# A change to a kernel

A Trainium2 kernel in Tile for eight cores. Each change is traced through the code before it is run; then its result is given, and at the end why.

## The inputs

From the reference program:

~~~python
D_MODEL = 1024
BATCH = 1
SEQ = 1024
DEPTH = 1
HEAD_DIM = 64
A_HEADS = 8
A_KV = 2
A_REP = A_HEADS // A_KV
A_WINDOW = 128
A_BLOCK = 128
B_HEADS = 8
B_KV = 2
B_REP = B_HEADS // B_KV
CMP_LEN = 32
CMP_STRIDE = 16
CMP_HIDDEN = 256
SEL_BLOCK = 64
SEL_TOPN = 16
SEL_Q_CHUNK = 64
B_WINDOW = 512
B_WIN_BLOCK = 128
N_BUCKETS = 32
MAX_EXACT = 16
MAX_DIST = 128
TOTAL_HEADS = A_HEADS + B_HEADS
N_GROUPS = 4
EXPERTS_PER_GROUP = 8
N_EXPERTS = N_GROUPS * EXPERTS_PER_GROUP
TOP_K_IN_GROUP = 2
EXPERT_FF = 512
MOE_BLOCK = 128
RMS_EPS = 1e-5
NEG = -1e30
FORCE = 1e9
A_QW = A_HEADS * HEAD_DIM
A_KVW = A_KV * HEAD_DIM
B_QW = B_HEADS * HEAD_DIM
B_KVW = B_KV * HEAD_DIM
IN_SIZES = (A_QW, A_KVW, A_KVW, B_QW, B_KVW, B_KVW, B_KVW, B_KVW, B_KVW, B_KVW, 3 * B_HEADS, 2 * D_MODEL)
IN_COLS = sum(IN_SIZES)
kernel_name = "hybrid_swa_sink_nsa_hier_moe"
_drawn_inputs = setup_float32
def setup_float32(seed: int = 0) -> dict:
    key = jax.random.key(0)
    keys = iter(jax.random.split(key, 24))
    nrm = lambda shape, scale: jax.random.normal(next(keys), shape, jnp.float32) * scale
    L = DEPTH
    return {
        "x": nrm((BATCH, SEQ, D_MODEL), 1.0),
        "rel_bias": nrm((N_BUCKETS, TOTAL_HEADS), 0.5),
        "norm_mix": 1.0 + nrm((L, D_MODEL), 0.1),
        "w_in": nrm((L, D_MODEL, IN_COLS), D_MODEL ** -0.5),
        "a_sinks": nrm((L, A_HEADS), 0.5),
        "cmp_pos_k": nrm((L, CMP_LEN, HEAD_DIM), 0.5),
        "cmp_w1_k": nrm((L, CMP_LEN * HEAD_DIM, CMP_HIDDEN), (CMP_LEN * HEAD_DIM) ** -0.5),
        "cmp_w2_k": nrm((L, CMP_HIDDEN, HEAD_DIM), CMP_HIDDEN ** -0.5),
        "cmp_pos_v": nrm((L, CMP_LEN, HEAD_DIM), 0.5),
        "cmp_w1_v": nrm((L, CMP_LEN * HEAD_DIM, CMP_HIDDEN), (CMP_LEN * HEAD_DIM) ** -0.5),
        "cmp_w2_v": nrm((L, CMP_HIDDEN, HEAD_DIM), CMP_HIDDEN ** -0.5),
        "w_br_a": nrm((L, A_QW, D_MODEL), A_QW ** -0.5),
        "w_br_b": nrm((L, B_QW, D_MODEL), B_QW ** -0.5),
        "w_out": nrm((L, D_MODEL, D_MODEL), D_MODEL ** -0.5),
        "norm_ffn": 1.0 + nrm((L, D_MODEL), 0.1),
        "w_group": nrm((L, D_MODEL, N_GROUPS), D_MODEL ** -0.5),
        "b_group": nrm((L, N_GROUPS), 0.01),
        "w_expert": nrm((L, D_MODEL, N_EXPERTS), D_MODEL ** -0.5),
        "b_expert": nrm((L, N_EXPERTS), 0.01),
        "w1": nrm((L, N_EXPERTS, D_MODEL, EXPERT_FF), D_MODEL ** -0.5),
        "w3": nrm((L, N_EXPERTS, D_MODEL, EXPERT_FF), D_MODEL ** -0.5),
        "w2": nrm((L, N_EXPERTS, EXPERT_FF, D_MODEL), EXPERT_FF ** -0.5),
        "norm_final": 1.0 + nrm((D_MODEL,), 0.1),
    }
def setup_float32(seed=0):
    import zlib
    import numpy as np
    out = dict(_drawn_inputs(seed))
    spreads = {}
    factors = {'a_sinks': 6.97, 'b_group': 3.968, 'b_expert': 4.384}
    for name, (base, spread) in spreads.items():
        noise = np.random.default_rng([zlib.crc32(name.encode()), seed]).standard_normal(out[name].shape)
        drawn = base * np.exp(spread * noise) if base else spread * noise
        out[name] = __import__('jax').numpy.asarray(drawn.astype(out[name].dtype))
    for name, factor in factors.items():
        out[name] = (out[name] * factor).astype(out[name].dtype)
    return out
def setup_inputs():
    return {k: jnp.asarray(v).astype(jnp.bfloat16) for k, v in setup_float32(0).items()}
~~~

## The kernel

This version passes the check below. Parts that the changes do not touch are left out, as marked.

~~~python
import math
import ml_dtypes
import numpy as np
import concourse.bass as bass
from concourse import mybir
from concourse.libnrt import PhysicalAddress, get_dma_mask_from_physical, logical_to_physical_core_id
BF = mybir.dt.bfloat16
F32 = mybir.dt.float32
I32 = mybir.dt.int32
U32 = mybir.dt.uint32
ALU = mybir.AluOpType
ACTF = mybir.ActivationFunctionType
AX = mybir.AxisListType
GROUPS = [list(range(8))]
NEG = -1e30
EPS = 1e-5
S = 1024
D = 1024
P = 128
DBG = False
CAP = 128
def input_shard_spec():
    ax = ("core_a", "core_b", "hbm")
    return {
        "w1": (None, ax, None, None),
        "w3": (None, ax, None, None),
        "w2": (None, ax, None, None),
    }
def _bf(a):
    return np.ascontiguousarray(np.asarray(a, np.float32).astype(ml_dtypes.bfloat16))
def _bucket(n):
    n = np.maximum(n, 0)
    nf = np.maximum(n, 1).astype(np.float32)
    large = 16 + (np.log(nf / np.float32(16)) / np.float32(math.log(8.0)) * 16).astype(np.int32)
    large = np.minimum(large, 31)
    return np.where(n < 16, n, large)
def _constants():
    c = {}
    c["ident"] = _bf(np.eye(128))
    c["flip"] = _bf(np.eye(128)[::-1])
    c["identf"] = np.eye(128, dtype=np.float32)
    n = np.arange(384) - 127
    oh = np.zeros((33, 2, 384), np.float32)
    for which, lim in ((0, 128), (1, 10**6)):
        ok = (n >= 0) & (n < lim)
        oh[_bucket(n)[ok], which, np.arange(384)[ok]] = 1.0
        oh[32, which, ~ok] = NEG
    full = np.concatenate([oh, oh[:, :, ::-1]], axis=1)
    c["dist"] = _bf(full.reshape(33, 4 * 384))
    k = np.arange(128)[:, None]
# ... lines 51 to 60 left out
    c["iota"] = np.tile(np.arange(128, dtype=np.float32), (128, 1))
    c["iotab"] = _bf(np.tile(np.arange(128), (128, 1)))
# ... lines 63 to 69 left out
def kernel(tc, ins, outs):
    nc = tc.nc
    V, A, G, T, Y = nc.vector, nc.scalar, nc.gpsimd, nc.tensor, nc.sync
# ... lines 73 to 78 left out
    def dump(name, ap):
        if DBG:
            t = nc.dram_tensor("dbg_" + name, list(ap.shape), ap.dtype)
            Y.dma_start(out=t.ap() if hasattr(t, "ap") and callable(t.ap) else t[:], in_=ap)
    def bcast_row(src_row, n):
        return src_row.partition_broadcast(P)
    from contextlib import ExitStack
    with ExitStack() as top:
# ... lines 87 to 98 left out
        E = mybir.EngineType
        ordered = top.enter_context(ExitStack())
        ordered.enter_context(tc.manual_schedule(engines={E.PE, E.Activation, E.DVE, E.Pool, E.SP}))
# ... lines 102 to 104 left out
        zt = hold.tile([P, D], BF, name="zt")
        V.memset(zt[:], 0.0)
        xts = [xp.tile([P, D], BF, name="xt", bufs=8) for _ in range(8)]
        def load_x(i):
            Y.dma_start(out=xts[i][:], in_=x[0, i * P:(i + 1) * P, :])
        ident = hold.tile([P, P], BF, name="ident")
        relh = cp.tile([33, 2], BF, name="relh")
        V.memset(relh[:], 1.0)
        distoh = cp.tile([33, 768], BF, name="distoh")
        wKV = ap_.tile([P, 8, 128], BF, name="wKV")
        wQ = ap_.tile([P, 8, 128], BF, name="wQ")
        wG = ap_.tile([P, 8, 3], BF, name="wG")
        gnorm = cp.tile([8, P], BF, name="gnorm")
        gcolf = cp.tile([P, 8], F32, name="gcolf")
        g8col = cp.tile([P, 8], F32, name="g8col")
        mhalf = hold.tile([P, 8], F32, name="mhalf")
        V.memset(mhalf[:], -0.5)
        mhalf2 = cp.tile([P, 1], F32, name="mhalf2")
        onesm = hold.tile([P, P], BF, name="onesm")
        V.memset(onesm[:], 1.0)
        wrb = hold.tile([P, 8, 40], BF, name="wrb")
        V.memset(wrb[:], 0.0)
        rb_b = hold.tile([P, 40], BF, name="rb_b")
        V.memset(rb_b[:], NEG)
        def wcols(w, c0, col, n):
            Y.dma_start(out=w[:, :, c0:c0 + n], in_=w_in[0, :, bass.ds(col, n)].rearrange("(k p) c -> p k c", p=P))
# ... lines 131 to 134 left out
        A.activation(out=mhalf2[:], in_=mhalf[:, 0:1], func=ACTF.Square)
# ... lines 136 to 144 left out
        identf = hold.tile([P, P], F32, name="identf")
# ... lines 146 to 148 left out
        br = cp.tile([2, 2, 384], BF, name="br")
        scr = nc.dram_tensor("bias_rows", [2, 384], BF)
# ... lines 151 to 154 left out
        ccol_b = cp.tile([P, 1], BF, name="ccol_b")
        sink_b = cp.tile([P, 1], BF, name="sink_b")
        Y.dma_start(out=ccol_b[:], in_=ins["rel_bias"][31, bass.ds(pid + 8, 1)].partition_broadcast(P))
        Y.dma_start(out=sink_b[:], in_=ins["a_sinks"][0, bass.ds(pid, 1)].partition_broadcast(P))
        flip = cp.tile([P, P], BF, name="flip")
        m4 = cp.tile([P, P], BF, name="m4")
        posn = cp.tile([32, 128], BF, name="posn")
        cw2k = cp.tile([P, 2, 64], BF, name="cw2k")
        cw2v = cp.tile([P, 2, 64], BF, name="cw2v")
        mc = cp.tile([P, 512], BF, name="mc")
# ... lines 165 to 171 left out
        xres = hp.tile([P, D], BF, name="xres")
        gffn = hold.tile([P, D], BF, name="gffn")
        gfin = hold.tile([P, D], BF, name="gfin")
        iota = hold.tile([P, P], F32, name="iota")
        iotab = hold.tile([P, P], BF, name="iotab")
        tri = hold.tile([P, P], BF, name="tri")
        tok = hold.tile([P, 8, 4, 5], BF, name="tok")
        slotc = hold.tile([P, 2], F32, name="slotc")
# ... lines 180 to 193 left out
        wmg = ap_.tile([P, 8, 256], BF, name="wmg")
        dgs = ap_.tile([P, 8, P], F32, name="dgs", tag="big1")
        part0 = nc.dram_tensor("moe_part0", [S + P, 512], BF)
        part1 = nc.dram_tensor("moe_part1", [S + P, 512], BF)
        hn_all = nc.dram_tensor("hn_all", [S, D], BF)
        w1s, w3s, w2s = {}, {}, {}
        nbank = [0]
        def bank(shape, dt):
            nbank[0] += 1
            if nbank[0] % 2:
                return psT.tile(shape, dt, name="st", tag="st")
            return psO.tile(shape, dt, name="ot", tag="ot")
        pw = psS.tile([P, 1024], F32, name="sp")
        def warm(n):
            for _ in range(n):
                T.matmul(pw[:, 0:512], lhsT=zt[:, 0:P], rhs=zt[:, 0:512], start=True, stop=True)
        xT = ap_.tile([P, 8, S], BF, name="xT", tag="big0")
        ss = ap_.tile([P, 8], F32, name="ss")
        rstd = ap_.tile([P, 8], F32, name="rstd")
        hrstd = ap_.tile([P, 8], F32, name="hrstd")
        rrow = ap_.tile([P, S], F32, name="rrow")
        rps = psS.tile([P, 1024], F32, name="sp")
        onesf = cp.tile([P, P], F32, name="onesf")
        V.memset(onesf[:], 1.0)
        junk2 = hold.tile([P, D], BF, name="junk2")
        junk3 = gffn
        def square(i):
            A.activation(out=junk2[:], in_=xts[i][:], func=ACTF.Square, scale=1.0 / 32.0, accum_out=ss[:, i:i + 1])
        def square_v(i):
            V.scalar_tensor_tensor(out=junk3[:], in0=xts[i][:], scalar=1.0 / 1024.0, in1=xts[i][:], op0=ALU.mult, op1=ALU.mult, accum_out=ss[:, i:i + 1])
        def root(i, n):
            V.tensor_scalar(out=rstd[:, i:i + n], in0=ss[:, i:i + n], scalar1=EPS, scalar2=None, op0=ALU.add)
            G.tensor_tensor(out=rstd[:, i:i + n], in0=rstd[:, i:i + n], in1=mhalf[:, 0:n], op=ALU.pow)
        def spread(i, eng):
            dg = dgs[:, i, :]
            eng.tensor_scalar(out=dg, in0=identf[:], scalar1=rstd[:, i:i + 1], scalar2=None, op0=ALU.mult)
            T.matmul(rps[:, i * P:(i + 1) * P], lhsT=onesf[:], rhs=dg, start=True, stop=True)
        tps = {}
        def turn(i):
            tps[i] = bank([P, 8, P], BF)
            for k in range(8):
                T.transpose(out=tps[i][:, k, :], in_=xts[i][:, k * P:(k + 1) * P], identity=ident[:])
        def keep(i, eng):
            (A.copy if eng is A else V.tensor_copy)(out=xT[:, :, i * P:(i + 1) * P], in_=tps[i][:])
        qA = ap_.tile([P, S], BF, name="qA")
        qB = ap_.tile([P, S], BF, name="qB")
        kA = ap_.tile([P, S], BF, name="kA")
        kS = ap_.tile([P, S], BF, name="kS")
        kW = ap_.tile([P, S], BF, name="kW")
        kcm = ap_.tile([64, 64], BF, name="kcm")
        vcm = ap_.tile([P, P], BF, name="vcm")
        V.memset(vcm[:], 0.0)
        vA = ap_.tile([P, 8, 64], BF, name="vA")
        vS = ap_.tile([P, 8, 64], BF, name="vS")
        vW = ap_.tile([P, 8, 64], BF, name="vW")
        gate = ap_.tile([P, 8, 3], F32, name="gate")
        kck = ap_.tile([P, S + 32], BF, name="kck")
        kcv = ap_.tile([P, S + 32], BF, name="kcv")
        pay = ap_.tile([P, 1024], BF, name="pay")
        recv = wp.tile([P, 8, 1024], BF, name="recv", tag="late")
        ccol = cp.tile([P, 1], F32, name="ccol")
        sinkc = cp.tile([P, 1], F32, name="sinkc")
        nsink = cp.tile([P, 1], F32, name="nsink")
        btile = cp.tile([P, 2, 256], BF, name="btile")
        hid = ap_.tile([P, 4, 64], BF, name="hid")
        V.memset(hid[:, :, 63:64], 0.0)
        def gain(w, c0, c1):
            G.tensor_tensor(out=w[:, :, c0:c1], in0=w[:, :, c0:c1], in1=(g8col if w is wQ else gcolf)[:].unsqueeze(2).to_broadcast([P, 8, c1 - c0]), op=ALU.mult)
        def project(h, w, pp=None, ks=range(8)):
            pp = bank([P, 512], F32) if pp is None else pp
            for k in ks:
                T.matmul(pp[:], lhsT=w[:, k, :], rhs=xT[:, k, h * 512:(h + 1) * 512], start=(k == 0), stop=(k == 7))
            return pp
        def keep_rows(dst, pp, lo, n, h):
            V.tensor_tensor(out=dst, in0=pp[lo:lo + n, :], in1=rrow[lo:lo + n, h * 512:(h + 1) * 512], op=ALU.mult)
        def project_t(h, w, m):
            pv = bank([P, 512], F32)
            for i in range(4):
                for k in range(8):
                    T.matmul(pv[:, i * m:i * m + m], lhsT=xT[:, k, (4 * h + i) * P:(4 * h + i + 1) * P], rhs=w[:, k, :], start=(k == 0), stop=(k == 7))
            return pv[:, 0:4 * m].rearrange("p (i c) -> p i c", c=m)
        def keep_t(dst, pv, h, m):
            V.tensor_tensor(out=dst, in0=pv, in1=rstd[:, 4 * h:4 * h + 4].unsqueeze(2).to_broadcast([P, 4, m]), op=ALU.mult)
# ... lines 277 to 285 left out
        T.transpose(out=gp[:], in_=gnorm[:], identity=ident[0:8, 0:8])
        V.tensor_copy(out=gcolf[:], in_=gp[:])
        keep(1, V)
        V.tensor_scalar(out=g8col[:], in0=gcolf[:], scalar1=0.125, scalar2=None, op0=ALU.mult)
# ... lines 290 to 326 left out
        A.copy(out=rrow[:, 0:512], in_=rps[:, 0:512])
        A.copy(out=rrow[:, 512:1024], in_=rps[:, 512:1024])
# ... lines 329 to 342 left out
        def release(dst, src):
            G.tensor_copy(out=dst, in_=src)
        cw1 = ap_.tile([P, 2, 16, 256], BF, name="cw1", tag="big1")
# ... lines 346 to 357 left out
        V.tensor_scalar(out=hrstd[:], in0=rstd[:], scalar1=0.5, scalar2=None, op0=ALU.mult)
        V.tensor_copy(out=ccol[:], in_=ccol_b[:])
        V.tensor_copy(out=sinkc[:], in_=sink_b[:])
        V.tensor_scalar(out=nsink[:], in0=sinkc[:], scalar1=-1.0, scalar2=None, op0=ALU.mult)
        V.tensor_scalar(out=qB[64:65, :], in0=kS[64:65, :], scalar1=ccol[64:65, :], scalar2=None, op0=ALU.mult)
        A.activation(out=gate[:], in_=gate[:], func=ACTF.Tanh, scale=0.5)
        V.tensor_scalar(out=gate[:], in0=gate[:], scalar1=1.0, scalar2=0.5, op0=ALU.add, op1=ALU.mult)
        pt = bank([P, 512], BF)
        T.transpose(out=pt[:, 0:32], in_=posn[:], identity=ident[0:32, 0:32])
# ... lines 367 to 369 left out
        mgs = hp.tile([P, 8, 256], BF, name="mgs", tag="mgs")
        tg = hp.tile([P, 2048], BF, name="tg")
        def merge_gate(c):
            pg = bank([P, 512], F32)
            for ii in range(2):
                for k in range(8):
                    T.matmul(pg[:, ii * 256:(ii + 1) * 256], lhsT=xT[:, k, (2 * c + ii) * P:(2 * c + ii + 1) * P], rhs=wmg[:, k, :], start=(k == 0), stop=(k == 7))
            for ii in range(2):
                A.activation(out=mgs[:, 2 * c + ii, :], in_=pg[:, ii * 256:(ii + 1) * 256], func=ACTF.Tanh, scale=hrstd[:, 2 * c + ii:2 * c + ii + 1])
# ... lines 379 to 382 left out
        for e in range(3):
            w1s[e] = wp.tile([P, 8, 512], BF, name=f"w1_{e}")
            w3s[e] = wp.tile([P, 8, 512], BF, name=f"w3_{e}")
        def load_w(e, which, src):
            t = (w1s, w2s, w3s)[which - 1][e]
            release(t[0:1, 0, 0:1], src)
            Y.dma_start(out=t[:, :, :], in_=ins[f"w{which}"][0, e].rearrange("(k p) f -> p k f", p=P))
# ... lines 390 to 393 left out
        def slot(kd):
            return bass.ds(grp * 4 + kd, 1)
        def turn_values(kd, v):
            pt = psT.tile([P, 8, 64], BF, name="st", tag="st")
            for i in range(8):
                T.transpose(out=pt[:, i, :], in_=recv[0:64, slot(kd), i * P:(i + 1) * P], identity=ident[0:64, 0:64])
            V.tensor_copy(out=v[:], in_=pt[:])
        csl = slot(1)
        V.tensor_copy(out=kA[0:64, :], in_=recv[64:128, slot(0), :])
        A.copy(out=kck[0:64, 0:1024], in_=recv[64:128, csl, :])
        V.tensor_copy(out=kck[64:128, 0:1023], in_=recv[64:128, csl, 1:1024])
        V.tensor_copy(out=kcv[0:64, 0:1024], in_=recv[0:64, csl, :])
        V.tensor_copy(out=kcv[64:128, 0:1023], in_=recv[0:64, csl, 1:1024])
        G.tensor_copy(out=kS[0:64, :], in_=recv[64:128, slot(2), :])
        G.tensor_copy(out=kW[0:64, :], in_=recv[64:128, slot(3), :])
        w2p = wp.tile([P, 2, 4, D], BF, name="w2p", tag="late")
        w2s[0], w2s[1] = w2p[:, 0], w2p[:, 1]
        osend = hp.tile([P, 8, P], BF, name="osend")
        orecv = hp.tile([P, 2, 8, 64], BF, name="orecv")
        den = ap_.tile([P, 8, 3], F32, name="den")
        neg = ap_.tile([P, 8, 3], F32, name="neg")
        denA = ap_.tile([P, 8], F32, name="denA")
        negA = ap_.tile([P, 8], F32, name="negA")
        es_a = ap_.tile([P, 8], F32, name="es_a")
        def near(sp, c, n, i, q, k, hh):
            b0 = i + 1 - n // P
            T.matmul(sp[:, c:c + n], lhsT=flip[:], rhs=btile[:, hh, 256 - n:256], start=True, stop=False)
            T.matmul(sp[:, c:c + n], lhsT=q[0:64, i * P:(i + 1) * P], rhs=k[0:64, b0 * P:b0 * P + n], start=False, stop=True)
        oA = psO.tile([P, 8, 64], F32, name="ot", tag="ot")
        def a_scores(g):
            sp = psS.tile([P, 1024], F32, name="sp")
# ... lines 425 to 434 left out
            pr = pTp.tile([P, 1024], BF, name="prc", bufs=2)
# ... lines 436 to 440 left out
        def a_values(g, pr):
            pt = psT.tile([P, 8, P], BF, name="st", tag="st")
            lo = 0 if g else 1
            for b in range(lo, 8):
                T.transpose(out=pt[:, b, :], in_=pr[:, b * P:(b + 1) * P], identity=ident[:])
            pT = pTp.tile([P, 8, P], BF, name="pT", bufs=3)
            V.tensor_copy(out=pT[:, lo:8], in_=pt[:, lo:8])
            for ii in range(4):
                i = 4 * g + ii
                if i:
                    T.matmul(oA[:, i, :], lhsT=pT[:, 2 * ii, :], rhs=vA[:, i - 1, :], start=True, stop=False)
                T.matmul(oA[:, i, :], lhsT=pT[:, 2 * ii + 1, :], rhs=vA[:, i, :], start=(i == 0), stop=True)
        def a_end():
            A.activation(out=es_a[:], in_=negA[:], func=ACTF.Exp, bias=sinkc[:])
            V.tensor_tensor(out=denA[:], in0=denA[:], in1=es_a[:], op=ALU.add)
            V.reciprocal(out=denA[:], in_=denA[:])
            V.tensor_tensor(out=osend[:, :, 0:64], in0=oA[:], in1=denA[:].unsqueeze(2).to_broadcast([P, 8, 64]), op=ALU.mult)
        xh = ap_.tile([P, 4, 63], F32, name="xh")
        x2 = ap_.tile([P, 4, 63], F32, name="x2")
        bcol = ap_.tile([P, 4], F32, name="bcol")
        phs = {}
        def compress(kv):
            t = kcv if kv else kck
            ph = phs[kv] = psT.tile([P, 2, 65], F32, name="st", tag="st")
            for m in range(2):
                for l in range(16):
                    T.matmul(ph[:, m, :], lhsT=cw1[:, kv, l, m * 128:(m + 1) * 128], rhs=t[:, 2 * l:2 * l + 1025:16],
                             start=(l == 0), stop=(l == 15), skip_group_check=True)
            c = slice(2 * kv, 2 * kv + 2)
            V.tensor_copy(out=bcol[:, c], in_=ph[:, :, 64])
            V.tensor_tensor(out=xh[:, c, :], in0=ph[:, :, 0:63], in1=bcol[:, c].unsqueeze(2).to_broadcast([P, 2, 63]), op=ALU.add)
        def gelu2():
            V.tensor_tensor(out=x2[:], in0=xh[:], in1=xh[:], op=ALU.mult)
            V.tensor_scalar(out=x2[:], in0=x2[:], scalar1=0.044715, scalar2=1.0, op0=ALU.mult, op1=ALU.add)
            V.tensor_tensor(out=x2[:], in0=x2[:], in1=xh[:], op=ALU.mult)
            A.activation(out=x2[:], in_=x2[:], func=ACTF.Tanh, scale=math.sqrt(2.0 / math.pi))
        def gelu2_end():
            V.scalar_tensor_tensor(out=hid[:, :, 0:63], in0=x2[:], scalar=1.0, in1=xh[:], op0=ALU.add, op1=ALU.mult)
            pk = psT.tile([P, 512], F32, name="st", tag="st")
            for m in range(2):
                T.matmul(pk[0:64, 0:64], lhsT=cw2k[:, m, :], rhs=hid[:, m, :], start=(m == 0), stop=(m == 1))
            for m in range(2):
                T.matmul(pk[0:64, 64:128], lhsT=hid[:, 2 + m, :], rhs=cw2v[:, m, :], start=(m == 0), stop=(m == 1))
            V.tensor_scalar(out=kcm[:], in0=pk[0:64, 0:64], scalar1=0.5, scalar2=None, op0=ALU.mult)
            for half in range(2):
                A.activation(out=vcm[half * 64:half * 64 + 64, half * 64:half * 64 + 64], in_=pk[0:64, 64:128], func=ACTF.Copy, scale=0.5)
        pcT = ap_.tile([P, 4, P], BF, name="pcT")
        sc = ap_.tile([P, 8, 64], F32, name="sc")
        pcs = ap_.tile([P, 8, 64], BF, name="pcs")
        def compressed_scores():
            sp = psS.tile([P, 1024], F32, name="sp")
            T.matmul(sp[:, 0:512], lhsT=ident[:], rhs=mc[:], start=True, stop=False, skip_group_check=True)
            for i in range(8):
                T.matmul(sp[:, i * 64:(i + 1) * 64], lhsT=qB[0:64, i * P:(i + 1) * P], rhs=kcm[:], start=False, stop=(i == 7), skip_group_check=True)
            s3 = sp[:, 0:512].rearrange("p (i n) -> p i n", n=64)
            V.tensor_reduce(out=neg[:, :, 0], in_=s3, axis=AX.X, op=ALU.max, negate=True)
            V.tensor_scalar(out=neg[:, :, 0], in0=neg[:, :, 0], scalar1=1e20, scalar2=None, op0=ALU.min)
            V.tensor_tensor(out=sc[:], in0=s3, in1=neg[:, :, 0:1].to_broadcast([P, 8, 64]), op=ALU.add)
            A.activation(out=pcs[:], in_=sc[:], func=ACTF.Exp)
        def compressed_turn():
            V.tensor_reduce(out=den[:, :, 0], in_=pcs[:], axis=AX.X, op=ALU.add)
            V.tensor_scalar(out=den[:, :, 0], in0=den[:, :, 0], scalar1=1e-30, scalar2=None, op0=ALU.max)
            pt = psT.tile([P, 4, P], BF, name="st", tag="st")
            for c in range(4):
                T.transpose(out=pt[:, c, :], in_=pcs[:, 2 * c:2 * c + 2, :].rearrange("p i n -> p (i n)"), identity=ident[:])
            A.copy(out=pcT[:], in_=pt[:])
        def score_mm(i, k, wb, edge):
            jlo = max(0, i - wb)
            sp = psS.tile([P, 1024], F32, name="sp")
# ... lines 510 to 525 left out
        def score_exp(i, spc, bi):
            sp, col, blocks = spc
            ng = neg[:, i, bi:bi + 1]
            V.tensor_reduce(out=ng, in_=sp[:, 0:col], axis=AX.X, op=ALU.max, negate=True)
            pr = pTp.tile([P, 1024 if bi == 1 else 640], BF, name="prc" if bi == 1 else "pr", bufs=2)
            A.activation(out=pr[:, 0:col], in_=sp[:, 0:col], func=ACTF.Exp, bias=ng, accum_out=den[:, i, bi:bi + 1])
            return pr, blocks
        def turn_probs(pr, blocks):
            pt = psT.tile([P, 8, P], BF, name="st", tag="st")
            for b in range(len(blocks)):
                T.transpose(out=pt[:, b, :], in_=pr[:, b * P:(b + 1) * P], identity=ident[:])
            return pt
        def keep_probs(pt, blocks, eng):
            pT = pTp.tile([P, 8, P], BF, name="pT", bufs=3)
            (A.copy if eng is A else V.tensor_copy)(out=pT[:, 0:len(blocks)], in_=pt[:, 0:len(blocks)])
            return pT
        def values(o, pT, blocks, v):
            for n, j in enumerate(blocks):
                T.matmul(o, lhsT=pT[:, n, :], rhs=v[:, j, :], start=(n == 0), stop=(n == len(blocks) - 1))
        obs = {}
        def b_end(pi):
            i = 2 * pi
            T.matmul(obs[pi][:, :, 0, :], lhsT=pcT[:, pi, :], rhs=vcm[:].rearrange("p (a d) -> p a d", a=2), start=True, stop=True)
            r = ap_.tile([P, 2, 3], F32, name="rg", bufs=2)
            V.reciprocal(out=r[:], in_=den[:, i:i + 2, :])
            V.tensor_tensor(out=r[:], in0=r[:], in1=gate[:, i:i + 2, :], op=ALU.mult)
            ac = ap_.tile([P, 2, 3, 64], F32, name="ac", bufs=2)
            V.tensor_tensor(out=ac[:], in0=obs[pi][:], in1=r[:].unsqueeze(3).to_broadcast([P, 2, 3, 64]), op=ALU.mult)
            eng = V if pi == 3 else G
            eng.tensor_tensor(out=ac[:, :, 0, :], in0=ac[:, :, 0, :], in1=ac[:, :, 1, :], op=ALU.add)
            eng.tensor_tensor(out=osend[:, i:i + 2, 64:128], in0=ac[:, :, 0, :], in1=ac[:, :, 2, :], op=ALU.add)
# ... lines 557 to 559 left out
        p1 = a_scores(1)
# ... lines 561 to 566 left out
        wbr = ap_.tile([P, 8, D], BF, name="wbr", tag="big0")
        wout = ap_.tile([P, 8, D], BF, name="wout", tag="big1")
# ... lines 569 to 571 left out
        def load_m(t, k0, nm, r0, src):
            release(t[0:1, k0, 0:1], src)
            Y.dma_start(out=t[:, k0:k0 + 4, :], in_=ins[nm][0, r0:r0 + 512].rearrange("(k p) c -> p k c", p=P))
        ps_ = pw_ = None
        for i in range(9):
# ... lines 577 to 603 left out
            if i:
                pi = (i - 1) // 2
                if i % 2:
                    obs[pi] = psO.tile([P, 2, 3, 64], F32, name="ot", tag="ot")
# ... lines 608 to 622 left out
        pw = psT.tile([P, 512], F32, name="st", tag="st")
# ... lines 624 to 628 left out
        oT = hp.tile([P, 2, 4, P], BF, name="oT")
# ... lines 630 to 634 left out
        merT = hp.tile([P, 8, P], BF, name="merT")
        yab = [psS.tile([P, 2, 512], F32, name="sp") for _ in range(2)]
# ... lines 637 to 641 left out
        wr = hold.tile([P, 8, 40], F32, name="wr")
        rbias = hold.tile([P, 40], F32, name="rbias")
        G.tensor_copy(out=wr[:], in_=wrb[:])
        G.tensor_copy(out=rbias[:], in_=rb_b[:])
        for c in range(2):
            gab = hp.tile([P, 2, 512], BF, name="gab", bufs=2)
# ... lines 648 to 654 left out
        hres = hold.tile([P, D], F32, name="hres")
        hg = hold.tile([P, D], F32, name="hg")
        st2 = hold.tile([P, 8], F32, name="st2")
        hnT = hp.tile([P, 8, P], F32, name="hnT", tag="mgs")
        hnb = hold.tile([P, D], BF, name="hnb")
        lg = hold.tile([P, 40], F32, name="lg")
# ... lines 661 to 676 left out
        V.scalar_tensor_tensor(out=st2[:, 2:3], in0=st2[:, 0:1], scalar=EPS, in1=st2[:, 1:2], op0=ALU.add, op1=ALU.add)
        G.tensor_tensor(out=st2[:, 2:3], in0=st2[:, 2:3], in1=mhalf[:, 0:1], op=ALU.pow)
        V.tensor_scalar(out=hnb[:, 0:512], in0=hg[:, 0:512], scalar1=st2[:, 2:3], scalar2=None, op0=ALU.mult)
        A.activation(out=hnb[:, 512:1024], in_=hg[:, 512:1024], func=ACTF.Copy, scale=st2[:, 2:3])
        with tc.collective(replica_groups=GROUPS, shared_outs=[hn_all[:, :]], sems=1, stream="hn") as cc:
            inc = cc.remote_dma_broadcast_einops(hn_all[:, 0:512], hnb[:, 0:512], remote_sem=cc.sems[0], repeat="R p f -> S (R p) f")
            cc.wait_inc(cc.sems[0], inc, acquire=[hn_all[:, 0:512]])
        pl = bank([P, 512], F32)
        for k in range(8):
            T.matmul(pl[:, 0:40], lhsT=hnT[:, k, :], rhs=wr[:, k, :], start=(k == 0), stop=(k == 7))
        V.scalar_tensor_tensor(out=lg[:], in0=pl[:, 0:40], scalar=st2[:, 2:3], in1=rbias[:], op0=ALU.mult, op1=ALU.add)
        es1.close()
        mp = top.enter_context(tc.sbuf_pool(name="moe", bufs=1, reuse_waits="tile"))
        ps = top.enter_context(tc.psum_pool(name="ps_m", bufs=1))
        fin = mp.tile([P, 2, 8, 512], BF, name="fin")
        for e in range(2, 4):
            w2s[e] = mp.tile([P, 4, D], BF, name=f"w2_{e}")
        w1s[3] = mp.tile([P, 8, 512], BF, name="w1_3")
        w3s[3] = mp.tile([P, 8, 512], BF, name="w3_3")
        g8 = mp.tile([P, 8], F32, name="g8")
        gi8 = mp.tile([P, 8], U32, name="gi8")
        gif = mp.tile([P, 1], F32, name="gif")
        rs = mp.tile([P, 8], F32, name="rs")
        ge = mp.tile([P, 4], F32, name="ge")
        V.max(out=g8[:], in_=lg[:, 0:8])
        V.max_index(out=gi8[:], in_max=g8[:], in_values=lg[:, 0:8])
        V.tensor_copy(out=gif[:], in_=gi8[:, 0:1])
        V.tensor_scalar(out=rs[:, 0:1], in0=g8[:, 0:1], scalar1=-1.0, scalar2=None, op0=ALU.mult)
        A.activation(out=ge[:], in_=lg[:, 0:4], func=ACTF.Exp, bias=rs[:, 0:1], accum_out=rs[:, 1:2])
        gm = mp.tile([P, 4], F32, name="gm")
        V.tensor_scalar(out=gm[:], in0=iota[:, 0:4], scalar1=gif[:], scalar2=NEG, op0=ALU.not_equal, op1=ALU.mult)
        em = mp.tile([P, 32], F32, name="em")
        V.tensor_tensor(out=em[:].rearrange("p (g e) -> p g e", e=8), in0=lg[:, 8:40].rearrange("p (g e) -> p g e", e=8),
                        in1=gm[:].unsqueeze(2).to_broadcast([P, 4, 8]), op=ALU.add)
        e8 = mp.tile([P, 8], F32, name="e8")
        ei8 = mp.tile([P, 8], U32, name="ei8")
        eif = mp.tile([P, 2], F32, name="eif")
        V.max(out=e8[:], in_=em[:])
        V.max_index(out=ei8[:], in_max=e8[:], in_values=em[:])
        V.tensor_copy(out=eif[:], in_=ei8[:, 0:2])
        V.tensor_tensor(out=rs[:, 2:3], in0=e8[:, 1:2], in1=e8[:, 0:1], op=ALU.subtract)
        A.activation(out=rs[:, 3:4], in_=rs[:, 2:3], func=ACTF.Exp)
        V.scalar_tensor_tensor(out=rs[:, 4:5], in0=rs[:, 3:4], scalar=1.0, in1=rs[:, 1:2], op0=ALU.add, op1=ALU.mult)
        V.reciprocal(out=rs[:, 5:6], in_=rs[:, 4:5])
        V.tensor_tensor(out=rs[:, 6:7], in0=rs[:, 5:6], in1=rs[:, 3:4], op=ALU.mult)
        wmine = mp.tile([P, 2, 32], F32, name="wmine")
        wall = mp.tile([P, 8, 2, 32], F32, name="wall")
        w2nd = mp.tile([P, 2, 32], F32, name="w2nd")
        V.tensor_scalar(out=wmine[:, 1, :], in0=iota[:, 0:32], scalar1=eif[:, 0:1], scalar2=None, op0=ALU.is_equal)
        V.tensor_scalar(out=w2nd[:, 1, :], in0=iota[:, 0:32], scalar1=eif[:, 1:2], scalar2=None, op0=ALU.is_equal)
        V.tensor_scalar(out=w2nd[:, 0, :], in0=w2nd[:, 1, :], scalar1=rs[:, 6:7], scalar2=None, op0=ALU.mult)
        V.scalar_tensor_tensor(out=wmine[:, 0, :], in0=wmine[:, 1, :], scalar=rs[:, 5:6], in1=w2nd[:, 0, :], op0=ALU.mult, op1=ALU.add)
        V.tensor_tensor(out=wmine[:, 1, :], in0=wmine[:, 1, :], in1=w2nd[:, 1, :], op=ALU.add)
        dump("wmine", wmine[:].rearrange("p a b -> p (a b)"))
        with tc.collective(replica_groups=GROUPS, shared_outs=[wall[:]], sems=1, stream="wr") as cc:
            inc = cc.remote_dma_broadcast_einops(wall[:], wmine[:], remote_sem=cc.sems[0], repeat="R p a f -> S p R a f")
            cc.wait_inc(cc.sems[0], inc, acquire=[wall[:]])
        with tc.collective(replica_groups=GROUPS, shared_outs=[hn_all[:, :]], sems=1, stream="hn2") as cc:
            inc = cc.remote_dma_broadcast_einops(hn_all[:, 512:1024], hnb[:, 512:1024], remote_sem=cc.sems[0], repeat="R p f -> S (R p) f")
            cc.wait_inc(cc.sems[0], inc, acquire=[hn_all[:, 512:1024]])
        mkb = mp.tile([P, 8, 4], BF, name="mkb")
        mkn = mp.tile([P, 8, 4], F32, name="mkn")
        wl = mp.tile([P, 8, 4], F32, name="wl")
        own = bass.ds(pid * 4, 4)
        V.tensor_copy(out=mkb[:], in_=wall[:, :, 1, own])
        pc = ps.tile([P, 512], F32, name="pb", bufs=2)
        T.matmul(pc[:, 0:32], lhsT=tri[:], rhs=mkb[:].rearrange("p t e -> p (t e)"), start=True, stop=False, skip_group_check=True)
        for t in range(7):
            T.matmul(pc[:, 4 * t + 4:32].rearrange("p (t e) -> p t e", e=4), lhsT=onesm[:],
                     rhs=mkb[:, t:t + 1, :].to_broadcast([P, 7 - t, 4]), start=False, stop=(t == 6), skip_group_check=True)
        V.tensor_scalar(out=mkn[:], in0=wall[:, :, 1, own], scalar1=1.0, scalar2=1e6, op0=ALU.subtract, op1=ALU.mult)
        V.tensor_copy(out=wl[:], in_=wall[:, :, 0, own])
        pos = mp.tile([P, 32], F32, name="pos")
        V.tensor_tensor(out=pos[:], in0=pc[:, 0:32], in1=mkn[:].rearrange("p t e -> p (t e)"), op=ALU.add)
        V.tensor_copy(out=tok[:, :, :, 3], in_=wl[:])
        V.tensor_tensor(out=tok[:, :, :, 4], in0=wl[:], in1=tok[:, :, :, 3], op=ALU.subtract)
        parts = (part0, part1)
        nri = mp.tile([P, 1], I32, name="nri")
        def moe_round(first=False):
            ys, sis, wss, xgs = [], [], [], []
            posb = mp.tile([P, 8, 4], BF, name="posb")
            V.tensor_copy(out=posb[:], in_=pos[:].rearrange("p (t e) -> p t e", e=4))
            ohs, ixs, gis = {}, {}, {}
            def one_hot(e):
                oh = ohs[e] = mp.tile([P, 8, CAP], BF, name="oh", bufs=2)
                V.tensor_tensor(out=oh[:], in0=iotab[:, 0:CAP].unsqueeze(1).to_broadcast([P, 8, CAP]), in1=posb[:, :, e:e + 1].to_broadcast([P, 8, CAP]), op=ALU.is_equal)
            def fetch(e):
                pi = ps.tile([P, 512], F32, name="pb", bufs=2)
                for t in range(8):
                    T.matmul(pi[0:CAP, 0:5], lhsT=ohs[e][:, t, :], rhs=tok[:, t, e, :], start=(t == 0), stop=(t == 7))
                ix = ixs[e] = mp.tile([CAP, 5], F32, name="ix", bufs=4)
                gi = gis[e] = mp.tile([CAP, 1], I32, name="gi", bufs=4)
                V.tensor_copy(out=ix[:], in_=pi[0:CAP, 0:5])
                V.tensor_tensor(out=gi[:], in0=ix[:, 0:1], in1=ix[:, 1:2], op=ALU.add)
                xg = mp.tile([CAP, D], BF, name="xg", bufs=4)
                G.indirect_dma_start(out=xg[:], out_offset=None, in_=hn_all[:, :], in_offset=bass.IndirectOffsetOnAxis(ap=gi[:], axis=0))
                xgs.append(xg)
            one_hot(0)
            one_hot(1)
            fetch(0)
            one_hot(2)
            fetch(1)
            one_hot(3)
            fetch(2)
            fetch(3)
            for e in range(4):
                sf = mp.tile([CAP, 1], F32, name="sf", bufs=4)
                si = mp.tile([CAP, 1], I32, name="si", bufs=4)
                ws = mp.tile([CAP, 1], F32, name="ws", bufs=4)
                V.scalar_tensor_tensor(out=sf[:], in0=ixs[e][:, 2:3], scalar=slotc[0:CAP, 1:2], in1=gis[e][:], op0=ALU.mult, op1=ALU.add)
                V.tensor_scalar(out=si[:], in0=sf[:], scalar1=slotc[0:CAP, 0:1], scalar2=None, op0=ALU.add)
                V.tensor_tensor(out=ws[:], in0=ixs[e][:, 3:4], in1=ixs[e][:, 4:5], op=ALU.add)
                sis.append(si)
                wss.append(ws)
            if first:
                load_w(1, 2, gis[3][0:1, 0:1])
                load_w(2, 2, gis[3][0:1, 0:1])
                load_w(3, 1, xgs[3][0:1, 0:1])
                load_w(3, 3, xgs[3][0:1, 0:1])
                load_w(3, 2, xgs[3][0:1, 0:1])
                for c in range(2):
                    G.memset(fin[:, c], 0.0)
            if first:
                pn = ps.tile([P, 512], F32, name="pb", bufs=2)
                for t in range(8):
                    T.matmul(pn[:, 0:4], lhsT=onesm[:], rhs=mkb[:, t, :], start=(t == 0), stop=(t == 7))
                cmax = mp.tile([P, 1], F32, name="cmax")
                V.tensor_reduce(out=cmax[:], in_=pn[:, 0:4], axis=AX.X, op=ALU.max)
                V.tensor_copy(out=nri[:], in_=cmax[:])
            hTs = {}
            def second(e):
                for c in range(2):
                    py = ps.tile([P, 512], F32, name="py", bufs=2)
                    for f in range(4):
                        T.matmul(py[0:CAP, :], lhsT=hTs[e][:, f * CAP:(f + 1) * CAP], rhs=w2s[e][:, f, c * 512:(c + 1) * 512],
                                 start=(f == 0), stop=(f == 3))
                    y = mp.tile([CAP, 512], BF, name="y", bufs=4)
                    if c:
                        V.tensor_scalar(out=y[:], in0=py[0:CAP, :], scalar1=wss[e][:], scalar2=None, op0=ALU.mult)
                    else:
                        A.activation(out=y[:], in_=py[0:CAP, :], func=ACTF.Copy, scale=wss[e][:])
                    G.indirect_dma_start(out=parts[c][:, :], out_offset=bass.IndirectOffsetOnAxis(ap=sis[e][:], axis=0), in_=y[:], in_offset=None,
                                         compute_op=ALU.add)
                    ys.append(y)
            xgTs = {}
            def turn_rows(e):
                xgT = xgTs[e] = mp.tile([P, 8, CAP], BF, name="xgT", bufs=2)
                pt = ps.tile([P, 8, P], BF, name="pb", bufs=2)
                for k in range(8):
                    T.transpose(out=pt[:, k, 0:CAP], in_=xgs[e][:, k * P:(k + 1) * P], identity=ident[0:CAP, 0:CAP])
                V.tensor_copy(out=xgT[:, 0:4], in_=pt[:, 0:4, 0:CAP])
                A.copy(out=xgT[:, 4:8], in_=pt[:, 4:8, 0:CAP])
            def first_layer(w, pp, e):
                for f in range(4):
                    for k in range(8):
                        T.matmul(pp[:, f * CAP:(f + 1) * CAP], lhsT=w[:, k, f * P:(f + 1) * P], rhs=xgTs[e][:, k, :],
                                 start=(k == 0), stop=(k == 7))
            turn_rows(0)
            for e in range(4):
                p1 = ps.tile([P, 512], F32, name="p1", bufs=1)
                first_layer(w1s[e], p1, e)
                th = mp.tile([P, 4 * CAP], F32, name="th", bufs=2)
                A.activation(out=th[:], in_=p1[:, 0:4 * CAP], func=ACTF.Tanh, scale=0.5)
                V.scalar_tensor_tensor(out=th[:], in0=th[:], scalar=1.0, in1=p1[:, 0:4 * CAP], op0=ALU.add, op1=ALU.mult)
# ... lines 841 to 844 left out
                p3 = ps.tile([P, 512], F32, name="p3", bufs=1)
                first_layer(w3s[e], p3, e)
                hT = hTs[e] = mp.tile([P, 4 * CAP], BF, name="hT", bufs=2)
                V.scalar_tensor_tensor(out=hT[:], in0=th[:], scalar=0.5, in1=p3[:, 0:4 * CAP], op0=ALU.mult, op1=ALU.mult)
            second(3)
            return ys
        ys = moe_round(True)
        pes = [ps.tile([P, 512], F32, name="pe", bufs=2) for _ in range(2)]
        for c in range(2):
            T.matmul(pes[c][:], lhsT=identf[:], rhs=hres[:, c * 512:(c + 1) * 512], start=True, stop=False)
        warm = ps.tile([P, 512], F32, name="p1", bufs=1)
        for _ in range(24):
            T.matmul(warm[:], lhsT=ys[-1][:, 0:P], rhs=ys[-1][:], start=True, stop=True)
        ordered.close()
        cnt = nc.values_load(nri[0:1, 0:1], min_val=0, max_val=1024)
        with tc.If(cnt > CAP):
            with tc.For_i(CAP, cnt, CAP):
                V.tensor_scalar(out=pos[:], in0=pos[:], scalar1=float(CAP), scalar2=None, op0=ALU.subtract)
                moe_round()
        every = mp.tile([P, 2, 8, 512], BF, name="every")
        with tc.collective(replica_groups=GROUPS, shared_outs=[every[:]], sems=2, stream="rs") as cc:
            for c in range(2):
                inc = cc.remote_dma_broadcast_einops(every[:, c], parts[c][0:S, :], remote_sem=cc.sems[c], rearrange="R (S p) d -> S p R d", sizes={"p": P})
                cc.wait_inc(cc.sems[c], inc, acquire=[every[:, c]])
        hg2 = mp.tile([P, D], F32, name="hg2")
        for c in range(2):
            cs = slice(c * 512, (c + 1) * 512)
            for r in range(8):
                T.matmul(pes[c][:], lhsT=ident[:], rhs=every[:, c, r, :], start=False, stop=(r == 7))
            A.activation(out=junk2[:, cs], in_=pes[c][:], func=ACTF.Square, scale=1.0 / 32.0, accum_out=st2[:, 3 + c:4 + c])
            if c:
                V.scalar_tensor_tensor(out=st2[:, 5:6], in0=st2[:, 3:4], scalar=EPS, in1=st2[:, 4:5], op0=ALU.add, op1=ALU.add)
            V.tensor_tensor(out=hg2[:, cs], in0=pes[c][:], in1=gfin[:, cs], op=ALU.mult)
        G.tensor_tensor(out=st2[:, 5:6], in0=st2[:, 5:6], in1=mhalf[:, 0:1], op=ALU.pow)
        obs2 = [mp.tile([P, 512], BF, name=f"ob{c}") for c in range(2)]
        V.tensor_scalar(out=obs2[0][:], in0=hg2[:, 0:512], scalar1=st2[:, 5:6], scalar2=None, op0=ALU.mult)
        A.activation(out=obs2[1][:], in_=hg2[:, 512:1024], func=ACTF.Copy, scale=st2[:, 5:6])
        with tc.collective(replica_groups=GROUPS, shared_outs=[fin[:]], sems=2, stream="fin") as cc:
            for arm in tc.SwitchCoreId([E.Pool], n=128):
                first = arm.logical - arm.logical % 8
                phys = [logical_to_physical_core_id(first + r, arm.node_id_4) for r in range(8)]
                me = arm.logical % 8
                if me:
# ... lines 888 to 905 left out
~~~

## The check

Each version is built for the chip and then run in the instruction-level simulator with its race detector on. The run must end, and the outputs must be finite and agree with the reference within bounds. A version can fail by a data race, a semaphore race, a deadlock, NaN or inf, wrong values, a read of memory that it has not written, or a refusal by the build. The simulator fills memory that was never written with NaN and refuses most reads of bytes that still belong to an earlier tile. Tile gives a tile its slot at its first write; tiles of one tag take their slots in the order in which the code first writes them, while other ready work may be reordered; a deadlock over slots is found when the kernel is built.

## Change 1, to the kernel above

~~~diff
--- before.py
+++ after.py
@@ -19,6 +19,7 @@
 P = 128
 DBG = False
 CAP = 128
+LOW = 96
 def input_shard_spec():
     ax = ("core_a", "core_b", "hbm")
     return {
@@ -752,14 +753,18 @@
         V.tensor_tensor(out=tok[:, :, :, 4], in0=wl[:], in1=tok[:, :, :, 3], op=ALU.subtract)
         parts = (part0, part1)
         nri = mp.tile([P, 1], I32, name="nri")
-        def moe_round(first=False):
-            ys, sis, wss, xgs = [], [], [], []
+        xgs = [mp.tile([CAP, D], BF, name=f"xg{e}") for e in range(4)]
+        sis = [mp.tile([CAP, 1], I32, name=f"si{e}") for e in range(4)]
+        wss = [mp.tile([CAP, 1], F32, name=f"ws{e}") for e in range(4)]
+        def dispatch(first=False):
             posb = mp.tile([P, 8, 4], BF, name="posb")
             V.tensor_copy(out=posb[:], in_=pos[:].rearrange("p (t e) -> p t e", e=4))
             ohs, ixs, gis = {}, {}, {}
-            def one_hot(e):
-                oh = ohs[e] = mp.tile([P, 8, CAP], BF, name="oh", bufs=2)
-                V.tensor_tensor(out=oh[:], in0=iotab[:, 0:CAP].unsqueeze(1).to_broadcast([P, 8, CAP]), in1=posb[:, :, e:e + 1].to_broadcast([P, 8, CAP]), op=ALU.is_equal)
+            def one_hot(e, h):
+                if not h:
+                    ohs[e] = mp.tile([P, 8, CAP], BF, name="oh", bufs=3)
+                ts = slice(4 * h, 4 * h + 4)
+                V.tensor_tensor(out=ohs[e][:, ts], in0=iotab[:, 0:CAP].unsqueeze(1).to_broadcast([P, 4, CAP]), in1=posb[:, ts, e:e + 1].to_broadcast([P, 4, CAP]), op=ALU.is_equal)
             def fetch(e):
                 pi = ps.tile([P, 512], F32, name="pb", bufs=2)
                 for t in range(8):
@@ -768,26 +773,28 @@
                 gi = gis[e] = mp.tile([CAP, 1], I32, name="gi", bufs=4)
                 V.tensor_copy(out=ix[:], in_=pi[0:CAP, 0:5])
                 V.tensor_tensor(out=gi[:], in0=ix[:, 0:1], in1=ix[:, 1:2], op=ALU.add)
-                xg = mp.tile([CAP, D], BF, name="xg", bufs=4)
-                G.indirect_dma_start(out=xg[:], out_offset=None, in_=hn_all[:, :], in_offset=bass.IndirectOffsetOnAxis(ap=gi[:], axis=0))
-                xgs.append(xg)
-            one_hot(0)
-            one_hot(1)
-            fetch(0)
-            one_hot(2)
-            fetch(1)
-            one_hot(3)
-            fetch(2)
-            fetch(3)
+                G.indirect_dma_start(out=xgs[e][:], out_offset=None, in_=hn_all[:, :], in_offset=bass.IndirectOffsetOnAxis(ap=gi[:], axis=0))
+            one_hot(0, 0)
+            one_hot(0, 1)
+            for e in range(4):
+                if e < 3:
+                    one_hot(e + 1, 0)
+                fetch(e)
+                if e < 3:
+                    one_hot(e + 1, 1)
+                if first and e == 2:
+                    pn = ps.tile([P, 512], F32, name="py", bufs=2)
+                    for t in range(8):
+                        T.matmul(pn[:, 0:4], lhsT=onesm[:], rhs=mkb[:, t, :], start=(t == 0), stop=(t == 7))
+                    cmax = mp.tile([P, 1], F32, name="cmax")
+                    V.tensor_reduce(out=cmax[:], in_=pn[:, 0:4], axis=AX.X, op=ALU.max)
+                    V.tensor_copy(out=nri[:], in_=cmax[:])
             for e in range(4):
                 sf = mp.tile([CAP, 1], F32, name="sf", bufs=4)
-                si = mp.tile([CAP, 1], I32, name="si", bufs=4)
-                ws = mp.tile([CAP, 1], F32, name="ws", bufs=4)
+                si, ws = sis[e], wss[e]
                 V.scalar_tensor_tensor(out=sf[:], in0=ixs[e][:, 2:3], scalar=slotc[0:CAP, 1:2], in1=gis[e][:], op0=ALU.mult, op1=ALU.add)
                 V.tensor_scalar(out=si[:], in0=sf[:], scalar1=slotc[0:CAP, 0:1], scalar2=None, op0=ALU.add)
                 V.tensor_tensor(out=ws[:], in0=ixs[e][:, 3:4], in1=ixs[e][:, 4:5], op=ALU.add)
-                sis.append(si)
-                wss.append(ws)
             if first:
                 load_w(1, 2, gis[3][0:1, 0:1])
                 load_w(2, 2, gis[3][0:1, 0:1])
@@ -796,48 +803,40 @@
                 load_w(3, 2, xgs[3][0:1, 0:1])
                 for c in range(2):
                     G.memset(fin[:, c], 0.0)
-            if first:
-                pn = ps.tile([P, 512], F32, name="pb", bufs=2)
-                for t in range(8):
-                    T.matmul(pn[:, 0:4], lhsT=onesm[:], rhs=mkb[:, t, :], start=(t == 0), stop=(t == 7))
-                cmax = mp.tile([P, 1], F32, name="cmax")
-                V.tensor_reduce(out=cmax[:], in_=pn[:, 0:4], axis=AX.X, op=ALU.max)
-                V.tensor_copy(out=nri[:], in_=cmax[:])
-            hTs = {}
+        def mlp(n):
+            hTs, xgTs = {}, {}
             def second(e):
                 for c in range(2):
                     py = ps.tile([P, 512], F32, name="py", bufs=2)
                     for f in range(4):
-                        T.matmul(py[0:CAP, :], lhsT=hTs[e][:, f * CAP:(f + 1) * CAP], rhs=w2s[e][:, f, c * 512:(c + 1) * 512],
+                        T.matmul(py[0:n, :], lhsT=hTs[e][:, f * n:(f + 1) * n], rhs=w2s[e][:, f, c * 512:(c + 1) * 512],
                                  start=(f == 0), stop=(f == 3))
                     y = mp.tile([CAP, 512], BF, name="y", bufs=4)
                     if c:
-                        V.tensor_scalar(out=y[:], in0=py[0:CAP, :], scalar1=wss[e][:], scalar2=None, op0=ALU.mult)
+                        V.tensor_scalar(out=y[0:n], in0=py[0:n, :], scalar1=wss[e][0:n], scalar2=None, op0=ALU.mult)
                     else:
-                        A.activation(out=y[:], in_=py[0:CAP, :], func=ACTF.Copy, scale=wss[e][:])
-                    G.indirect_dma_start(out=parts[c][:, :], out_offset=bass.IndirectOffsetOnAxis(ap=sis[e][:], axis=0), in_=y[:], in_offset=None,
+                        A.activation(out=y[0:n], in_=py[0:n, :], func=ACTF.Copy, scale=wss[e][0:n])
+                    G.indirect_dma_start(out=parts[c][:, :], out_offset=bass.IndirectOffsetOnAxis(ap=sis[e][0:n], axis=0), in_=y[0:n], in_offset=None,
                                          compute_op=ALU.add)
-                    ys.append(y)
-            xgTs = {}
             def turn_rows(e):
                 xgT = xgTs[e] = mp.tile([P, 8, CAP], BF, name="xgT", bufs=2)
                 pt = ps.tile([P, 8, P], BF, name="pb", bufs=2)
                 for k in range(8):
-                    T.transpose(out=pt[:, k, 0:CAP], in_=xgs[e][:, k * P:(k + 1) * P], identity=ident[0:CAP, 0:CAP])
-                V.tensor_copy(out=xgT[:, 0:4], in_=pt[:, 0:4, 0:CAP])
-                A.copy(out=xgT[:, 4:8], in_=pt[:, 4:8, 0:CAP])
+                    T.transpose(out=pt[:, k, 0:n], in_=xgs[e][0:n, k * P:(k + 1) * P], identity=ident[0:n, 0:n])
+                V.tensor_copy(out=xgT[:, 0:4, 0:n], in_=pt[:, 0:4, 0:n])
+                A.copy(out=xgT[:, 4:8, 0:n], in_=pt[:, 4:8, 0:n])
             def first_layer(w, pp, e):
                 for f in range(4):
                     for k in range(8):
-                        T.matmul(pp[:, f * CAP:(f + 1) * CAP], lhsT=w[:, k, f * P:(f + 1) * P], rhs=xgTs[e][:, k, :],
+                        T.matmul(pp[:, f * n:(f + 1) * n], lhsT=w[:, k, f * P:(f + 1) * P], rhs=xgTs[e][:, k, 0:n],
                                  start=(k == 0), stop=(k == 7))
             turn_rows(0)
             for e in range(4):
                 p1 = ps.tile([P, 512], F32, name="p1", bufs=1)
                 first_layer(w1s[e], p1, e)
                 th = mp.tile([P, 4 * CAP], F32, name="th", bufs=2)
-                A.activation(out=th[:], in_=p1[:, 0:4 * CAP], func=ACTF.Tanh, scale=0.5)
-                V.scalar_tensor_tensor(out=th[:], in0=th[:], scalar=1.0, in1=p1[:, 0:4 * CAP], op0=ALU.add, op1=ALU.mult)
+                A.activation(out=th[:, 0:4 * n], in_=p1[:, 0:4 * n], func=ACTF.Tanh, scale=0.5)
+                V.scalar_tensor_tensor(out=th[:, 0:4 * n], in0=th[:, 0:4 * n], scalar=1.0, in1=p1[:, 0:4 * n], op0=ALU.add, op1=ALU.mult)
                 if e:
                     second(e - 1)
                 if e < 3:
@@ -845,22 +844,25 @@
                 p3 = ps.tile([P, 512], F32, name="p3", bufs=1)
                 first_layer(w3s[e], p3, e)
                 hT = hTs[e] = mp.tile([P, 4 * CAP], BF, name="hT", bufs=2)
-                V.scalar_tensor_tensor(out=hT[:], in0=th[:], scalar=0.5, in1=p3[:, 0:4 * CAP], op0=ALU.mult, op1=ALU.mult)
+                V.scalar_tensor_tensor(out=hT[:, 0:4 * n], in0=th[:, 0:4 * n], scalar=0.5, in1=p3[:, 0:4 * n], op0=ALU.mult, op1=ALU.mult)
             second(3)
-            return ys
-        ys = moe_round(True)
+        dispatch(True)
+        cnt = nc.values_load(nri[0:1, 0:1], min_val=0, max_val=1024)
+        with tc.If(cnt <= LOW) as fits:
+            mlp(LOW)
+        with fits.Else():
+            mlp(CAP)
+            with tc.If(cnt > CAP):
+                with tc.For_i(CAP, cnt, CAP):
+                    V.tensor_scalar(out=pos[:], in0=pos[:], scalar1=float(CAP), scalar2=None, op0=ALU.subtract)
+                    dispatch()
+                    mlp(CAP)
         pes = [ps.tile([P, 512], F32, name="pe", bufs=2) for _ in range(2)]
         for c in range(2):
             T.matmul(pes[c][:], lhsT=identf[:], rhs=hres[:, c * 512:(c + 1) * 512], start=True, stop=False)
         warm = ps.tile([P, 512], F32, name="p1", bufs=1)
         for _ in range(24):
-            T.matmul(warm[:], lhsT=ys[-1][:, 0:P], rhs=ys[-1][:], start=True, stop=True)
-        ordered.close()
-        cnt = nc.values_load(nri[0:1, 0:1], min_val=0, max_val=1024)
-        with tc.If(cnt > CAP):
-            with tc.For_i(CAP, cnt, CAP):
-                V.tensor_scalar(out=pos[:], in0=pos[:], scalar1=float(CAP), scalar2=None, op0=ALU.subtract)
-                moe_round()
+            T.matmul(warm[:], lhsT=zt[:, 0:P], rhs=zt[:, 0:512], start=True, stop=True)
         every = mp.tile([P, 2, 8, 512], BF, name="every")
         with tc.collective(replica_groups=GROUPS, shared_outs=[every[:]], sems=2, stream="rs") as cc:
             for c in range(2):
~~~

### Trace

1. The hunks, in order.
   - `LOW = 96`: a Python constant.
   - `xgs`, `sis`, `wss`: four named single tiles each (`xg0`..`xg3` and so on, pool `mp`), in place of tags `xg`, `si`, `ws` with `bufs=4`.
   - `moe_round` becomes `dispatch(first)`. `one_hot(e, h)` writes half of `oh` (t 0–3 or 4–7), and tag `oh` goes from 2 to 3 slots.
   - The `pn`/`cmax`/`nri` count moves to between fetch(2) and fetch(3), and `pn` moves from tag `pb` to tag `py`.
   - `mlp(n)` replaces CAP by n in PSUM columns, partitions, the transpose identity and the scatter offsets.
   - `cnt` is loaded before the first mlp. `If(cnt <= LOW)` runs mlp(96); `Else` runs mlp(128) and the overflow loop.
   - `ordered.close()` goes, `pes` now follows the branches, and the warm matmuls read `zt`.

2. One-hot halves. Could `fetch(e)` read a half not yet written? It reads `ohs[e][:, t, :]` for t 0..7.
   - Before the loop, one_hot(0,0) and one_hot(0,1) fill all of `ohs[0]`.
   - Trip e=0: one_hot(1,0), fetch(0), one_hot(1,1). Trip e=1: one_hot(2,0), fetch(1), with both halves of `ohs[1]` written. Trip e=2: one_hot(3,0), fetch(2), one_hot(3,1), the count. Trip e=3: only fetch(3).
   - Shapes: `oh[:, ts]` is [P,4,128], and `posb[:, ts, e:e+1].to_broadcast([P, 4, CAP])` matches it.
   - Every half precedes its reader.

3. Slots of `oh`. `ohs[3]` is first written at e=2 and takes the slot of `ohs[0]`. The readers of `ohs[0]` are the matmuls of fetch(0), traced at e=0. On VectorE, the write of `ohs[3]` waits only for those TensorE matmuls, which need nothing later from VectorE except a `pb` slot. Those matmuls use the first `pi`, so the slot is available. At e=2 the third `pi` needs the first released by `V.tensor_copy(out=ix[:], ...)`, traced at e=0. No cycle is present. Three slots of 2 KiB replace two: growth is 2 KiB, and the total cannot be formed from the printed code.

4. PSUM. Tags in `ps` are `pb` 2, `py` 2, `p1` 1, `p3` 1, `pe` 2, eight banks in all, as before. `pn` is the first `py` tile. Its only reader is the `V.tensor_reduce` into `cmax`, traced before any `second`. Moving it adds no bank.

5. The count. `pn[:, 0:4]` sums `onesm` times `mkb[:, t, :]`; `mkb` is written from `wall` before dispatch, and `onesm` is memset to 1. The integer sum reaches fp32 PSUM, and `nri` is written on VectorE before `values_load` reads it. Only `dispatch(True)` writes `nri`, so `cnt` is not altered by the loop.

6. Does cutting to 96 lose tokens? `cnt` is the largest count among the core's four experts. With `cnt <= 96`, ranks run from 0 to 95 if `tri` counts strictly earlier tokens. The constant is in the omitted part of `_constants`. The existing `If(cnt > CAP)` with `iotab[:, 0:CAP]` needs the same zero-based rank to be right at 128, so the two guards are alike. Slots 96–127 then have empty one-hot columns, so `ws` there is zero and leaving out their rows drops only zero contributions.

7. mlp(96), operand by operand.
   - `turn_rows`: input `xgs[e][0:96, 128 columns]`, identity [96,96], output `pt[:, k, 0:96]`. The Trainium skill's PSUM page says a 2-byte transpose writes slots in pairs, so odd counts or starts off a 4-byte boundary go astray. Here the count is 96, even, and each k starts at k·256 bytes.
   - Evacuation writes `xgT[:, 0:4, 0:n]` and `[:, 4:8, 0:n]`; `first_layer` reads only `0:n`.
   - `pp[:, f*96:(f+1)*96]`: columns 0–95, 96–191, 192–287, 288–383, inside one bank. Each f closes its eight-step group before the next `start`, so clearing the bank's bits cuts no open sum.
   - `th`, `hT`: written and read in 0:384 only. `py[0:96]` is written in full by M=96 at partition 0; `y[0:96]` is scaled by `wss[e][0:96]` and scattered by `sis[e][0:96]`. The unwritten columns and rows are never read.

   No NaN route appears here.

8. Rewriting `xgs`, `sis` and `wss` in the overflow loop. Could the second dispatch overwrite `sis[e]` or `xgs[e]` under a reader still in flight? The gather into `xgs[e]` follows the previous mlp's transposes; the write of `sis[e]` follows the previous scatter, which names it in `IndirectOffsetOnAxis(ap=sis[e][0:n], axis=0)`. These are write-after-read pairs on the same tiles, for which the scheduler tracks access history and emits waits. Two scatters onto `part0` are successive accesses of one DRAM tensor. The DMA page warns that an accumulate reads and later writes with nothing holding the bytes; successive experts already meet that need through the tracked dependency on `parts[c]`. The old first round and loop body stood in the same relation.

9. Weights. `load_w(3, ...)` is issued before the branch, and both arms read `w1s[3]`, `w3s[3]`, `w2s[3]`. The wait for those DMAs must therefore appear in each arm; it is attached to the first reader in that arm, since the tile's writer is traced outside. The releases read `gis[3]` and `xgs[3]`, written by fetch(3), before the Pool engine comes to the branch. No weight load depends on anything in an arm, so an engine entering its arm waits on work already issued.

10. Branch structure. `with fits.Else()` directly follows the If, as the construct asks. The inner `If(cnt > CAP)` and `For_i(CAP, cnt, CAP)` use a register loaded once. With cnt = 100 the loop is skipped; with cnt = 130 it runs one trip, at 128, after `pos` loses 128. Both arms allocate `y`, `hT`, `th`, `xgT`, `pb`, `p1`, `p3`, `py` by tag, and each arm consumes its own tiles. The old loop already reused these tags in a conditional block. All scatters occur in an arm, and `every` reads `parts` after the join.

11. `ordered.close()` removed. The manual schedule now covers the If, the loop, the last collectives and `SwitchCoreId`, ending when `top` unwinds. Does code order on the engines create a cycle?
    - TensorE order: arm, `pes`, 24 warm matmuls, accumulation onto `pes`.
    - In the "rs" block, send 0 and wait 0 precede send 1 and wait 1, the same on all cores; core r's send 0 needs only its own scatters.
    - The final operations are written in dependency order: square, `st2[:, 5:6]`, the pow on GpSimd, then the scaled outputs. Lines 888–905 are not visible.

    No printed pair waits backwards. Whether control flow is accepted inside the manual schedule is not shown by the printed lines, so it remains unsettled and decides nothing.

12. Warm and `pes`. `zt` is [P,1024] BF in pool `hold`, which also holds `hres` and `st2` used later, so it is alive, and it is memset to zero. The `warm` tile takes tag `p1`, whose last reader is in an arm. `ys`, formerly its operand, has no remaining printed use. `pes` starts with `start=True` in its own two banks; warm runs in another bank, so no bits of `pes` are cleared before the `start=False` matmuls.

13. Weighing. No printed line gives a stale read, a short write, an open group cut off or a slot cycle. The riskiest new access is the 96-row scatter and its transposes; it closes on the consistent `0:n` ranges and on `If(cnt <= LOW)`. The residual doubt is the branch pair inside the still-open manual schedule, and after that the extra 2 KiB. The forecast is that the version passes.

Verdict before the run: it passes the check (chance of passing: 69 in 100).

### Result

The version passed the check.

## Why change 1 passed

A near version deadlocked:

~~~text
concourse.bass_interp.DeadlockException: Deadlock detected!
Tile xg_2443 (needed by I-2409, BassTileConditionalBlock from kernel.py::860) is waiting for a slot of tag 'xg' (without tag= or offset=, a tile's tag is its name) of pool 'moe' (bufs=4); all of that tag's slots are held by xg_1460, xg_1480, xg_1500, xg_1530.
If the tiles on a line above must be live at the same time, raise bufs= for their tag or give some of them another tag.
Core 0 deadlocked waiting for tile slot xg_2443 (space=SB, bytes=262144, tag=Some("xg_moe_1367")) in instruction I-2409
~~~

From that version to this one:

~~~diff
--- before.py
+++ after.py
@@ -754,6 +754,8 @@
         parts = (part0, part1)
         nri = mp.tile([P, 1], I32, name="nri")
+        xgs = [mp.tile([CAP, D], BF, name=f"xg{e}") for e in range(4)]
+        sis = [mp.tile([CAP, 1], I32, name=f"si{e}") for e in range(4)]
+        wss = [mp.tile([CAP, 1], F32, name=f"ws{e}") for e in range(4)]
         def dispatch(first=False):
-            xgs, sis, wss = [], [], []
             posb = mp.tile([P, 8, 4], BF, name="posb")
             V.tensor_copy(out=posb[:], in_=pos[:].rearrange("p (t e) -> p t e", e=4))
@@ -772,7 +774,5 @@
                 V.tensor_copy(out=ix[:], in_=pi[0:CAP, 0:5])
                 V.tensor_tensor(out=gi[:], in0=ix[:, 0:1], in1=ix[:, 1:2], op=ALU.add)
-                xg = mp.tile([CAP, D], BF, name="xg", bufs=4)
-                G.indirect_dma_start(out=xg[:], out_offset=None, in_=hn_all[:, :], in_offset=bass.IndirectOffsetOnAxis(ap=gi[:], axis=0))
-                xgs.append(xg)
+                G.indirect_dma_start(out=xgs[e][:], out_offset=None, in_=hn_all[:, :], in_offset=bass.IndirectOffsetOnAxis(ap=gi[:], axis=0))
             one_hot(0, 0)
             one_hot(0, 1)
@@ -792,11 +792,8 @@
             for e in range(4):
                 sf = mp.tile([CAP, 1], F32, name="sf", bufs=4)
-                si = mp.tile([CAP, 1], I32, name="si", bufs=4)
-                ws = mp.tile([CAP, 1], F32, name="ws", bufs=4)
+                si, ws = sis[e], wss[e]
                 V.scalar_tensor_tensor(out=sf[:], in0=ixs[e][:, 2:3], scalar=slotc[0:CAP, 1:2], in1=gis[e][:], op0=ALU.mult, op1=ALU.add)
                 V.tensor_scalar(out=si[:], in0=sf[:], scalar1=slotc[0:CAP, 0:1], scalar2=None, op0=ALU.add)
                 V.tensor_tensor(out=ws[:], in0=ixs[e][:, 3:4], in1=ixs[e][:, 4:5], op=ALU.add)
-                sis.append(si)
-                wss.append(ws)
             if first:
                 load_w(1, 2, gis[3][0:1, 0:1])
@@ -807,7 +804,5 @@
                 for c in range(2):
                     G.memset(fin[:, c], 0.0)
-            return xgs, sis, wss
-        def mlp(n, rows):
-            xgs, sis, wss = rows
+        def mlp(n):
             hTs, xgTs = {}, {}
             def second(e):
@@ -852,14 +847,15 @@
                 V.scalar_tensor_tensor(out=hT[:, 0:4 * n], in0=th[:, 0:4 * n], scalar=0.5, in1=p3[:, 0:4 * n], op0=ALU.mult, op1=ALU.mult)
             second(3)
-        rows = dispatch(True)
+        dispatch(True)
         cnt = nc.values_load(nri[0:1, 0:1], min_val=0, max_val=1024)
         with tc.If(cnt <= LOW) as fits:
-            mlp(LOW, rows)
+            mlp(LOW)
         with fits.Else():
-            mlp(CAP, rows)
+            mlp(CAP)
             with tc.If(cnt > CAP):
                 with tc.For_i(CAP, cnt, CAP):
                     V.tensor_scalar(out=pos[:], in0=pos[:], scalar1=float(CAP), scalar2=None, op0=ALU.subtract)
-                    mlp(CAP, dispatch())
+                    dispatch()
+                    mlp(CAP)
         pes = [ps.tile([P, 512], F32, name="pe", bufs=2) for _ in range(2)]
         for c in range(2):
~~~

The near version broke on a slot cycle across the branch. The language rule is that Tile's `If` schedules everything inside as one discrete unit. Both `mlp(LOW)` and `mlp(CAP)` read the first round's rows inside that unit, and the overflow loop in the same `Else` runs `dispatch()`, which needs rows again.

The near version made those rows with `mp.tile([CAP, D], BF, name="xg", bufs=4)`. Its message says `xg_2443`, needed by the `BassTileConditionalBlock` I-2409, waits while the four slots are held by `xg_1460`, `xg_1480`, `xg_1500` and `xg_1530`. Only `dispatch` makes tiles of this tag, four in each of its two calls, and the second call is inside the block, so the four holders are the first call's tiles. Their readers sit inside the outer `If`, so they cannot be released before that unit is done, and the inner `If(cnt > CAP)`, the block of the message, cannot be placed while they fill all four slots, since its own `dispatch()` needs new tiles of the tag.

The line that prevents this is `xgs = [mp.tile([CAP, D], BF, name=f"xg{e}") for e in range(4)]`. The four tiles are made once, and the loop's gather rewrites them in place, ordered by tracked dependencies. `sis` and `wss` had the same four-slot pattern and were changed too; the message names only `xg`.

Other dispatch tags (`oh`, `ix`, `gi`, `sf`, `posb`) have their first-round readers before the branch. In the kernel before the change, `moe_round(True)` finished with its rows outside the `If`, which left the slots releasable.

On a chip. No chip run of this version is shown, and a pass in the simulator leaves that open.

The trace in hindsight. The forecast was right, but the trace did not ask the deciding question. Step 8 came nearest: it saw the rows rewritten in place and tested only overwrite order, not whether slots could be freed across the block. Step 10 listed `y`, `hT`, `th` and the PSUM tags, and passed over the tiles that cross into the block.

Step 11's "wait 0 precede send 1" is false: `cc.wait_inc` by default executes nothing and does not hold send 1; later accesses of the buffer in `acquire=` wait for the count. The same step's "needs only its own scatters" is too strong, because a send also writes the peers' `every`, and peers wait for a collective's ready signals. Step 9's "attached to the first reader in that arm" was a guess. Step 6 leaned on the left-out `tri`.

The pass settles for this check that branches inside the still-open manual schedule build and that the added 2 KiB fits. Which arm ran is not printed.

To carry over. When a round's tiles are made before a Tile `If` and read inside it, check whether the same block also takes new tiles of that tag; if `bufs` is already filled by the outer tiles, the block waits on itself.
